# A change to a kernel

A Trainium2 kernel in raw Bass for eight cores. Each change is traced through the code before it is run; then its result is given, and at the end why.

## The inputs

From the reference program:

~~~python
D_MODEL = 1024
BATCH = 1
SEQ = 1024
DEPTH = 1
D_MIX = D_MODEL
ATTN_HEADS = 8
HEAD_DIM = 64
D_ATTN = ATTN_HEADS * HEAD_DIM
D_CONV = D_MIX - D_ATTN
CONV_GROUPS = 8
CONV_K = 31
DILATED_PATTERNS = ((128, 1), (512, 4), (2048, 16))
BLK = 128
D_FF = 2816
D_IN = 3 * D_ATTN + 2 * D_CONV
EPS = 1e-6
kernel_name = "hybrid_dilated_attn_conformer_conv_macaron"
_drawn_inputs = setup_inputs
def setup_inputs(seed: int = 0) -> dict:
    key = jax.random.key(seed)
    ks = jax.random.split(key, 20)
    L = DEPTH
    def nrm(k, shape, scale):
        return jax.random.normal(k, shape, jnp.float32) * scale
    def gain(k, shape):
        return 1.0 + 0.02 * jax.random.normal(k, shape, jnp.float32)
    return {
        "x": jax.random.normal(ks[0], (BATCH, SEQ, D_MODEL), jnp.float32),
        "ffn1_norm": gain(ks[1], (L, D_MODEL)),
        "ffn1_w_gate": nrm(ks[2], (L, D_MODEL, D_FF), D_MODEL ** -0.5),
        "ffn1_w_up": nrm(ks[3], (L, D_MODEL, D_FF), D_MODEL ** -0.5),
        "ffn1_w_down": nrm(ks[4], (L, D_FF, D_MODEL), D_FF ** -0.5),
        "mix_norm": gain(ks[5], (L, D_MODEL)),
        "w_in": nrm(ks[6], (L, D_MODEL, D_IN), D_MODEL ** -0.5),
        "q_norm": gain(ks[7], (L, HEAD_DIM)),
        "k_norm": gain(ks[8], (L, HEAD_DIM)),
        "conv_w": nrm(ks[9], (L, CONV_K, D_CONV), CONV_K ** -0.5),
        "conv_b": nrm(ks[10], (L, D_CONV), 0.02),
        "conv_ln_g": gain(ks[11], (L, D_CONV)),
        "conv_ln_b": nrm(ks[12], (L, D_CONV), 0.02),
        "w_out": nrm(ks[13], (L, D_MIX, D_MODEL), D_MIX ** -0.5),
        "ffn2_norm": gain(ks[14], (L, D_MODEL)),
        "ffn2_w_gate": nrm(ks[15], (L, D_MODEL, D_FF), D_MODEL ** -0.5),
        "ffn2_w_up": nrm(ks[16], (L, D_MODEL, D_FF), D_MODEL ** -0.5),
        "ffn2_w_down": nrm(ks[17], (L, D_FF, D_MODEL), D_FF ** -0.5),
    }
def setup_inputs(seed=0):
    import zlib
    import numpy as np
    out = dict(_drawn_inputs(seed))
    spreads = {}
    factors = {'ffn1_norm': 6.081,
     'mix_norm': 5.854,
     'q_norm': 8.0,
     'k_norm': 8.0,
     'conv_b': 29.312,
     'conv_ln_g': 47.432,
     'conv_ln_b': 56.912,
     'ffn2_norm': 7.826}
    for name, (base, spread) in spreads.items():
        noise = np.random.default_rng([zlib.crc32(name.encode()), seed]).standard_normal(out[name].shape)
        drawn = base * np.exp(spread * noise) if base else spread * noise
        out[name] = __import__('jax').numpy.asarray(drawn.astype(out[name].dtype))
    for name, factor in factors.items():
        out[name] = (out[name] * factor).astype(out[name].dtype)
    return out
~~~

## The kernel

This version passes the check below. Parts that the changes do not touch are left out, as marked.

~~~python
import concourse.bass as bass
from concourse import mybir
from contextlib import ExitStack
F32 = mybir.dt.float32
F32R = mybir.dt.float32r
ALU = mybir.AluOpType
ACT = mybir.ActivationFunctionType
AX = mybir.AxisListType
SBUF = 16512
P = 128
CORES = 8
D = 1024
SEQ = 1024
DT = D // P
FF = 2816
FT = FF // P
CHUNKS = FT // 2
HEADS, DH = 8, 64
PAIRS = HEADS // 2
# ... lines 20 to 23 left out
NQ = P
# ... lines 25 to 39 left out
UNIT = 1024
# ... lines 41 to 46 left out
U_WO = U_V + 4
U_FFN2 = U_WO + DT
UNITS = U_FFN2 + 6 * CHUNKS
WO_ORDER = [4, 5, 6, 0, 1, 7, 2, 3]
def gate_up_unit(c, j):
    return U_FFN2 + (j if c == 0 else 6 * c - 2 + j)
# ... lines 53 to 93 left out
def block_hi_order():
    order = [("front", 0), ("front", 1), ("back", 0), ("back", 1), ("unit", 2), ("unit", 3), ("unit", 4), ("unit", 5), ("key", X_T2),
             ("half", 0), ("key", X_T1), ("half", 1), ("pair", PLAIN), ("s12", PLAIN), ("s34", PLAIN), ("key", X_T3), ("key", X_T4),
             ("a22", PLAIN)]
    for k in range(PLAIN, FT):
        new = k + 1 < FT
        order += [("pair", k + 1), ("a22", k + 1)] if new else []
        order += [("half", k - 1)]
        order += [("s12", k + 1), ("s34", k + 1)] if new else [("half", k)]
    return {block: n + 1 for n, block in enumerate(order)}
def block_lo_order():
    order = [("front", 0), ("front", 1), ("back", 0), ("back", 1), ("unit", 2), ("unit", 3), ("unit", 4), ("unit", 5), ("half", 0),
             ("half", 1), ("key", X_T2), ("pair", PLAIN), ("s12", PLAIN), ("key", X_T1), ("s34", PLAIN), ("key", X_T3), ("key", X_T4),
             ("a22", PLAIN)]
    for k in range(PLAIN, FT):
        if k + 1 < FT:
            order += [("pair", k + 1), ("s12", k + 1), ("s34", k + 1), ("a22", k + 1), ("half", k - 1)]
        else:
            order += [("half", k - 1), ("half", k)]
# ... lines 113 to 115 left out
RAW_BASE = [16 * CHUNKS] * 2 + [16 + 32 * (CHUNKS - 1)] * 2 + [32 * len(range(i, FT, 3)) for i in range(3)] + [0] * 7
def half_done(j):
    c, h = divmod(j, 2)
    return 16 * (c + 1) if c in (0, CHUNKS - 1) else 16 * c + 8 * h + 8
# ... lines 120 to 136 left out
RING = [(U_FFN2 - U_CONV - IN_PLACE + i) % RAW for i in range(RAW)]
RAW_FIRST = [R_TMP, R_AHEAD, R_AHEAD + 1, R_H, RING[0], RING[1], R_H + 1, RING[2], RING[3]]
RAW_CYCLE = [R_TMP, R_H + 2, R_H + 3, R_AHEAD, R_H + 4, R_AHEAD + 1, R_H, RING[0], RING[1], R_H + 1, RING[2], RING[3]]
def slot_tables():
    raw, split = [], []
    for n in range(UNITS):
        m = n - U_FFN2
# ... lines 144 to 147 left out
            raw.append(R_PLACE + n - U_CONV if n < U_CONV + IN_PLACE else (n - U_CONV - IN_PLACE) % RAW)
            split.append((SPLIT_ORDER if n < U_Q else LATER_ORDER)[(n - U_CONV) % SPLIT])
        else:
            first = len(RAW_FIRST)
            raw.append(RAW_FIRST[m] if m < first else RAW_CYCLE[(m - first) % len(RAW_CYCLE)])
            split.append(FREED_ORDER[m % SPLIT_SLOTS])
    return raw, split
RAW_OF, SPLIT_OF = slot_tables()
HEAD_STEPS = [("probs", 0), ("probs", 1), ("weights", U_WO + 4), ("probs", 2), ("weights", U_WO + 5), ("probs", 3),
              ("weights", U_WO + 6), ("weights", U_WO + 7), ("head", 0), ("head", 1), ("weights", U_FFN2), ("head", 2), ("head", 3),
# ... lines 158 to 165 stand in the diff
    return U_Q <= n < U_WO + 4
C_G = {"ffn1": 0, "proj": 8, "ffn2": 16}
C_CW = 24
C_CB = C_CW + 4 * TAPS
C_LG = C_CB + 4
C_LB = C_LG + 4
C_QG = C_LB + 4
C_KG = C_QG + 1
C_N = C_KG + 1
S_NORM, S_ROWS, S_Q, S_K, S_N3, S_MAX, S_SUM, S_INV = 0, 6, 16, 24, 72, 80, 88, 96
S_N = 104
def build(nc, xT, stream, smalls, cols_in, ident_in, table_in, out):
    ctx = ExitStack()
    with ctx:
# ... lines 180 to 200 left out
        sm = at(210848, "sm", [P, S_N])
# ... lines 202 to 204 left out
        ident = at(211360, "ident", [P, P])
# ... lines 206 to 215 left out
        qh = at(98560, "qh", [P, PAIRS, NQ], F32R)
        wh = at(101376, "wh", [P, SPLIT, UNIT], F32R)
        mh = at(134144, "mh", [P, DT, NQ], F32R)
        wl = at(138240, "wl", [P, SPLIT, UNIT], F32R)
        ml = at(171008, "ml", [P, DT, NQ], F32R)
        ql = at(175104, "ql", [P, PAIRS, NQ], F32R)
        y = at(177152, "y", [P, 4, NQ])
        ahead = at(88576, "ahead", [P, AHEAD, UNIT])
        silu_out = at(201728, "silu_out", [P, 4, NQ])
        ps = ctx.enter_context(nc.psum_tensor("ps", [P, 8, 512], F32))
# ... lines 226 to 253 left out
        def split_buf(n, hi):
            s = SPLIT_OF[n]
            if s < SPLIT:
                return (wh if hi else wl)[:, s, :]
            s -= SPLIT
            if s < KH_FREED:
                return flat(kh if hi else kl, 0, UNIT, s * UNIT)
            return flat(xh if hi else xl, 0, UNIT, (s - KH_FREED) * UNIT)
# ... lines 262 to 265 left out
        def key_out(b, hi):
            skip = KT * P - KEYS if b == KT - 1 else 0
            return (kh if hi else kl)[:, :, KOFF[b] + skip:KOFF[b] + P]
# ... lines 269 to 273 left out
        def value_out(i, hi):
            buf = xh if hi else xl
# ... lines 276 to 278 left out
        def value(p, i, hi):
            buf = xh if hi else xl
            return buf[:, 4, p * P:(p + 1) * P] if i == KT - 1 else buf[:, p, i * P:(i + 1) * P]
        def pair_probs(p, hi):
            if p % 2 == 0:
                return flat(xh if hi else xl, 4, 2 * KW, ATT)
            return flat(kh if hi else kl, 0, 2 * KW, PAIRS * KEYS - 2 * KW)
        def turned_probs(n, hi):
            return pair_probs(n // 2, hi).rearrange("p (b e k) -> p b e k", e=2, k=P)[:, :, n % 2, :]
# ... lines 288 to 291 left out
        def score_bank(n):
            return 2 if n % 2 == 0 else 0
        def gated_hi(k, t):
            return kh[:, k % 4, th(t)]
        def gated_lo(k, t):
            return kl[:, k % 4, th(t)]
        STAT_BANK = {"ffn1": 4, "proj": 6}
        SCALE_BANK = {"ffn1": (5, 6), "proj": (7, 6)}
        TAP_BANK = 7
        def gain_in(d):
# ... lines 302 to 307 stand in the diff
        x_in = [[sem(f"x_in{t}_{d}") for d in range(4)] for t in range(2)]
        g_in = sem("g_in")
        c_in = sem("c_in")
        table_there = sem("table_there")
        front_in = [sem(f"front_in{n}") for n in range(2)]
        block_hi = sem("block_hi")
        block_lo = sem("block_lo")
        sums = sem("sums")
        t_raw = sem("t_raw")
        t1_diff = sem("t1_diff")
# ... lines 318 to 327 left out
        norms = {ph: {k: sem(f"{ph}_{k}") for k in
                      ("sq", "acc", "stat", "root", "inv", "kept", "spread", "scale", "along", "hi", "lo0", "lo1")}
# ... lines 330 to 347 left out
        qs = {k: sem(f"q_{k}") for k in ("done", "sq", "sum", "root", "inv", "tok", "turn", "gain", "hi", "lo")}
        ks = {k: sem(f"k_{k}") for k in ("done", "sq", "sum", "root", "inv", "tok", "turn", "hi", "lo")}
        ln = {k: sem(f"ln_{k}") for k in ("mean", "cent", "sq", "var", "root", "inv", "scaled", "out", "hi", "lo")}
# ... lines 351 to 367 left out
        n3 = {k: sem(f"n3_{k}") for k in ("res", "sq", "sum", "root", "inv", "turn", "hi", "lo")}
        f2 = {k: sem(f"f2_{k}") for k in ("gu", "silu", "mul", "turn", "hi", "lo", "down")}
# ... lines 370 to 374 left out
        def wait_lo(eng, n):
            eng.wait_ge(w_lo[owner(n)], sum(owner(m) == owner(n) for m in range(U_CONV, n + 1)))
        def wait_raw(eng, n):
            eng.wait_ge(raw_in[RAW_OF[n]], RAW_BASE[RAW_OF[n]] + 16 * sum(RAW_OF[m] == RAW_OF[n] for m in range(U_CONV, n + 1)))
        def wait_used(eng, n):
# ... lines 380 to 392 left out
            else:
                for c in range(CHUNKS):
                    for j in range(4):
                        if gate_up_unit(c, j) == n:
                            eng.wait_ge(f2["gu"], 4 * c + j + 1)
                    for f in range(2):
                        if down_unit(c, f) == n:
                            eng.wait_ge(f2["down"], 2 * c + f + 1)
# ... lines 401 to 421 left out
        def _(sp):
            def load_unit(n):
# ... lines 424 to 426 left out
                elif RAW_OF[n] == R_TMP:
                    sp.wait_ge(ks["sum"], KT)
                    sp.wait_ge(qs["lo"], 1)
# ... lines 430 to 465 left out
            for t in range(2):
# ... lines 467 to 471 left out
                if t == 0:
                    sp.dma_start(cols[:, :], cols_in).then_inc(c_in, 16)
                    sp.dma_start(ident[:, :], ident_in).then_inc(c_in, 16)
# ... lines 475 to 503 left out
        def _(pool):
            def lo_part(n):
                pool.wait_ge(w_hi, n - U_CONV + 1)
                pool.tensor_tensor(split_buf(n, False), raw_buf(n), split_buf(n, True).bitcast(F32),
                                   ALU.subtract).then_inc(w_lo["pool"], 1)
            for k in range(PLAIN):
                for t in range(2):
                    pool.wait_ge(norms["ffn1"]["along"], t + 1)
                    pool.wait_ge(g_silu[t], k + 1)
                    pool.tensor_tensor(tmp[:, t, :], tmp[:, t, :], along[:, t, :], ALU.mult).then_inc(g_scaled[t], 1)
            def sigmoid_scaled(p):
                pool.wait_ge(norms["proj"]["along"], 1)
                pool.wait_ge(sig_done, p + 1)
                pool.tensor_tensor(tmp[:, p % 2, 0:CONV], tmp[:, p % 2, 0:CONV], along[:, 0, C0:HALF], ALU.mult).then_inc(sig_scaled, 1)
# ... lines 518 to 535 left out
        def _(act):
            def hi_part(n):
                wait_raw(act, n)
                before = last_before(SPLIT_OF, n)
                if before is not None:
                    wait_used(act, before)
                elif SPLIT_OF[n] > SPLIT:
                    act.wait_ge(o_done, PAIRS)
                elif n >= U_FFN2:
                    act.wait_ge(s_done, HEADS)
                elif n < U_CONV + IN_PLACE:
                    wait_product(act, FT - 2, ("P2", "P7")[n - U_CONV])
                elif n < U_CONV + 6:
                    wait_product(act, FT - 1, "P4")
                else:
                    act.wait_ge(down_done, half_done(FT - 3) if n == U_CONV + 6 else 16 * CHUNKS)
                nc.scalar.activation(split_buf(n, True), raw_buf(n), ACT.Copy).then_inc(w_hi, 1)
# ... lines 553 to 618 left out
            def half_hi(j):
                act.wait_ge(raw_in[LANE_HALF + j % 3], 32 * (j // 3 + 1))
                nc.scalar.activation(two(bh, half_slot(j)), two(br, half_slot(j)), ACT.Copy).then_inc(block_hi, 1)
            def turned_hi_x(i, done):
# ... lines 623 to 627 left out
                nc.scalar.activation(xoh[:, i, :, :].rearrange("p a n -> p (a n)"), xraw[:, i, :, :].rearrange("p a n -> p (a n)"),
                                     ACT.Copy).then_inc(block_hi, 1)
            def unit_hi(n):
# ... lines 631 to 633 left out
                else:
                    act.wait_ge(norms["ffn1"]["scale"], 2)
                    wait_up_in(act, 2)
                nc.scalar.activation(two(bh, UNIT_SLOT[n]), two(br, UNIT_SLOT[n]), ACT.Copy).then_inc(block_hi, 1)
# ... lines 638 to 674 left out
            for k in range(PLAIN, FT):
# ... lines 676 to 681 left out
                nc.scalar.activation(tmp[:, 0, :], ps[:, product_bank(k, "P1"), 0:HALF], ACT.Copy).then_inc(p1_read, 1)
# ... lines 683 to 693 left out
                for t in (1, 0):
                    act.wait_ge(g_scaled[t], 2 * k - PLAIN + 1)
                    nc.scalar.activation(tmp[:, t, :], tmp[:, t, :], ACT.Silu).then_inc(g_silu[t], 1)
# ... lines 697 to 699 left out
                nc.scalar.activation(kh[:, k % 4, :], kraw[:, k % 4, :], ACT.Copy).then_inc(act_hi, 1)
# ... lines 701 to 731 left out
            nc.scalar.activation(hq[:, :], flat(ps, 4, D), ACT.Copy).then_inc(hq_ready, 1)
# ... lines 733 to 739 left out
            def k_square(b):
# ... lines 741 to 745 left out
                nc.scalar.activation(flat(tmp, 0, ATT), ps[:, K_BANKS[b], :], ACT.Square,
                                     scale=sm[:, row_column(b):row_column(b) + 1]).then_inc(ks["sq"], 1)
            def k_root(b):
                act.wait_ge(ks["sum"], b + 1)
                nc.scalar.activation(sm[:, k_columns(b)], sm[:, k_columns(b)], ACT.Sqrt, bias=eps_col[:, 0:1],
                                     scale=1.0 / DH).then_inc(ks["root"], 1)
            def k_hi(b):
                act.wait_ge(ks["turn"], b + 1)
                nc.scalar.activation(key_out(b, True), key_turned(b), ACT.Copy, scale=consts[:, C_KG:C_KG + 1]).then_inc(ks["hi"], 1)
            def v_out(n):
# ... lines 756 to 758 left out
                nc.scalar.activation(value_out(i, True), ps[rows, V_BANKS[n], :].rearrange("p (a n) -> p a n", n=P),
                                     ACT.Copy, scale=sm[rows, row_column(i):row_column(i) + 1]).then_inc(v_hi, 1)
            def exponent(n):
                act.wait_ge(s_masked, n + 1)
                nc.scalar.activation(probs(n), probs(n), ACT.Exp, bias=sm[:, S_MAX + n:S_MAX + n + 1], scale=-1.0,
                                     accum_out=sm[:, S_SUM + n:S_SUM + n + 1]).then_inc(s_exp, 1)
# ... lines 765 to 768 left out
            nc.scalar.activation(flat(tmp, 2, ATT), ps[:, 4, :], ACT.Square, scale=sm[:, S_ROWS + KT:S_ROWS + KT + 1]).then_inc(qs["sq"], 1)
# ... lines 770 to 774 left out
            nc.scalar.activation(sm[:, S_Q:S_Q + HEADS], sm[:, S_Q:S_Q + HEADS], ACT.Sqrt, bias=eps_col[:, 0:1],
                                 scale=1.0 / DH).then_inc(qs["root"], 1)
# ... lines 777 to 779 left out
            nc.scalar.activation(qh[:, :, :].rearrange("p a n -> p (a n)"), flat(tmp, 2, ATT), ACT.Copy).then_inc(qs["hi"], 1)
# ... lines 781 to 794 left out
            hi_part(U_WO)
# ... lines 796 to 798 left out
            hi_part(U_WO + 1)
# ... lines 800 to 802 left out
            hi_part(U_WO + 2)
            hi_part(U_WO + 3)
            v_out(1)
            act.wait_ge(ln["scaled"], 4)
            for k in range(4):
                nc.scalar.activation(y[:, k, :], y[:, k, :], ACT.Silu, bias=consts[:, C_LB + k:C_LB + k + 1]).then_inc(ln["out"], 1)
            act.wait_ge(ln["out"], 4)
            nc.scalar.activation(mh[:, 4:8, :], y[:, :, :], ACT.Copy).then_inc(ln["hi"], 1)
# ... lines 811 to 817 left out
            def probs_hi(n):
# ... lines 819 to 821 left out
                nc.scalar.activation(turned_probs(n, True), turned_out(n), ACT.Copy).then_inc(pt_hi, 1)
            def head_hi(n):
# ... lines 824 to 826 left out
                nc.scalar.activation(mh[rows, p, :], ps[rows, 6 + p % 2, e * P:(e + 1) * P], ACT.Copy).then_inc(o_hi, 1)
            for step, n in HEAD_STEPS:
                {"probs": probs_hi, "head": head_hi, "weights": hi_part}[step](n)
            def gain_hi(d):
                act.wait_ge(n3["turn"], d // 4 + 1)
                if d % 4 >= 2:
                    act.wait_ge(n3["lo"], d - 1)
                g = C_G["ffn2"] + d
                nc.scalar.activation(mh[:, gain_place(d), :], gain_in(d), ACT.Copy, scale=consts[:, g:g + 1]).then_inc(n3["hi"], 1)
            for n in range(AFTER_HEADS, AFTER_HEADS + 3):
                hi_part(n)
            for c in range(2):
                if c:
                    hi_part(AFTER_HEADS + 3)
# ... lines 841 to 843 left out
                if c:
                    act.wait_ge(n3["sq"], 1)
                nc.scalar.activation(silu_out[:, :, :].rearrange("p a n -> p (a n)"), hq[:, c * 512:(c + 1) * 512], ACT.Square,
                                     accum_out=sm[:, S_N3 + c:S_N3 + c + 1]).then_inc(n3["sq"], 1)
            act.wait_ge(n3["sum"], 1)
            nc.scalar.activation(sm[:, S_N3 + 3:S_N3 + 4], sm[:, S_N3 + 2:S_N3 + 3], ACT.Sqrt, bias=eps_col[:, 0:1],
                                 scale=1.0 / D).then_inc(n3["root"], 1)
            def turned_hi(c):
                act.wait_ge(f2["turn"], c + 1)
                if c >= 2:
# ... lines 854 to 860 stand in the diff
                act.wait_ge(n3["inv"], 1)
                if c >= 2:
                    act.wait_ge(f2["mul"], c - 1)
                nc.scalar.activation(silu_out[:, 2 * (c % 2):2 * (c % 2) + 2, :].rearrange("p a n -> p (a n)"),
                                     ps[:, c % 2, 0:256], ACT.Silu, scale=sm[:, S_N3 + 4:S_N3 + 5]).then_inc(f2["silu"], 1)
# ... lines 866 to 871 stand in the diff
                if lo_by_pool(n):
                    return
                dve.wait_ge(w_hi, n - U_CONV + 1)
                nc.vector.tensor_tensor(split_buf(n, False), raw_buf(n), split_buf(n, True).bitcast(F32),
                                        ALU.subtract).then_inc(w_lo["dve"], 1)
            def inverse(ph, t):
                m = norms[ph]
                c = slice(3 * t, 3 * t + 3) if ph == "ffn1" or t == 0 else slice(S_ROWS + 2, S_ROWS + KT + 1)
                dve.wait_ge(m["root"], t + 1)
                nc.vector.reciprocal(sm[:, c], sm[:, c]).then_inc(m["inv"], 1)
                if ph == "ffn1":
                    dve.wait_ge(m["inv"], t + 1)
                    nc.vector.scalar_tensor_tensor(out=sm[:, c], in0=ps[:, STAT_BANK[ph], c], scalar=0.0, in1=sm[:, c],
                                                   op0=ALU.is_gt, op1=ALU.mult).then_inc(m["kept"], 1)
            def norm_lo(ph, t, d):
                m, g = norms[ph], C_G[ph] + d
                dve.wait_ge(m["hi"], 8 * t + d + 1)
                out_hi = x_plain(d, t, True) if ph == "ffn1" else xh[:, d, th(t)]
                out_lo = x_plain(d, t, False) if ph == "ffn1" else xl[:, d, th(t)]
                nc.vector.scalar_tensor_tensor(out=out_lo, in0=h[:, d, th(t)], scalar=consts[:, g:g + 1],
                                               in1=out_hi.bitcast(F32), op0=ALU.mult, op1=ALU.subtract).then_inc(m[f"lo{t}"], 1)
            nc.vector.memset(eps_col[:, 0:1], EPS).then_inc(const_ready, 1)
            nc.vector.memset(ones[:, :], 1.0 / ATT).then_inc(const_ready, 1)
            for n in range(2):
                s = UNIT_SLOT[n]
                dve.wait_ge(block_hi, HI["front", n])
                nc.vector.tensor_tensor(bl[:, s, :], br[:, s, :], bh[:, s, :].bitcast(F32), ALU.subtract).then_inc(block_lo, 1)
            dve.wait_ge(g_in, 16)
            for d in range(DT):
                if d == 4:
                    for n in range(2):
                        s = UNIT_SLOT[n] + 1
                        dve.wait_ge(block_hi, HI["back", n])
                        nc.vector.tensor_tensor(bl[:, s, :], br[:, s, :], bh[:, s, :].bitcast(F32), ALU.subtract).then_inc(block_lo, 1)
# ... lines 906 to 910 left out
            for n in (2, 3):
                s = UNIT_SLOT[n]
                dve.wait_ge(block_hi, HI["unit", n])
                nc.vector.tensor_tensor(two(bl, s), two(br, s), two(bh, s).bitcast(F32), ALU.subtract).then_inc(block_lo, 1)
            inverse("ffn1", 0)
            nc.vector.tensor_scalar(negqg[:, :], consts[:, C_QG:C_QG + 1], -(DH ** -0.5), None, ALU.mult)
            def scaled_gate(k, t):
# ... lines 918 to 921 left out
                nc.vector.tensor_tensor(tmp[:, t, :], ps[:, 2 * t, 0:HALF], along[:, t, :], ALU.mult).then_inc(g_read[t], 1)
            def gate_product(k, t):
# ... lines 924 to 927 left out
                nc.vector.tensor_tensor(tmp[:, 2 + t, :], tmp[:, t, :], ps[:, 2 * t + 1, 0:HALF], ALU.mult).then_inc(u_read[t], 1)
            def gated_rest(k, t):
                dve.wait_ge(act_hi, 2 * k + t + 1)
                nc.vector.tensor_tensor(gated_lo(k, t), tmp[:, 2 + t, :], gated_hi(k, t).bitcast(F32), ALU.subtract).then_inc(act_lo, 1)
            def add_down(q):
                c, d, t = DOWN_ORDER[q]
                dve.wait_ge(down_done, q + 1)
                nc.vector.scalar_tensor_tensor(out=h[:, d, th(t)], in0=ps[:, 4 + q % 4, 0:HALF], scalar=0.5, in1=h[:, d, th(t)],
                                               op0=ALU.mult, op1=ALU.add).then_inc(down_added, 1)
            def key_difference():
                nc.vector.tensor_tensor(xraw[:, X_T1, :, :], h[:, 0:4, th(1)], h[:, 0:4, th(0)], ALU.subtract).then_inc(t1_diff, 1)
            def key_gain():
                dve.wait_ge(t1_diff, 1)
                for d in range(4):
                    g = C_G["ffn1"] + d
                    nc.vector.tensor_scalar(xraw[:, X_T1, d, :], xraw[:, X_T1, d, :], consts[:, g:g + 1], None, ALU.mult).then_inc(t_raw, 1)
            def key_sum(i, minus, first, t):
                for d in range(4):
                    g = C_G["ffn1"] + first + d
                    dve.wait_ge(t_raw, (0 if i == X_T2 else 4) + d + 1)
                    nc.vector.scalar_tensor_tensor(out=xraw[:, i, d, :], in0=h[:, first + d, th(t)], scalar=consts[:, g:g + 1],
                                                   in1=xraw[:, minus, d, :], op0=ALU.mult, op1=ALU.subtract).then_inc(t_raw, 1)
            def key_lo(i):
                dve.wait_ge(block_hi, HI["key", i])
                dve.wait_ge(t_raw, 16)
                nc.vector.tensor_tensor(xol[:, i, :, :].rearrange("p a n -> p (a n)"), xraw[:, i, :, :].rearrange("p a n -> p (a n)"),
                                        xoh[:, i, :, :].rearrange("p a n -> p (a n)").bitcast(F32), ALU.subtract).then_inc(block_lo, 1)
            def s1_s2(k):
# ... lines 956 to 964 left out
                nc.vector.tensor_tensor(s2, s1, a11, ALU.subtract).then_inc(sums, 1)
            def s3_s4(k):
# ... lines 967 to 970 left out
                nc.vector.tensor_tensor(s3, a21[:, k % 2, :], a11, ALU.subtract).then_inc(sums, 1)
                dve.wait_ge(sums, 4 * (k - PLAIN) + 2)
                nc.vector.tensor_tensor(s4, a12, s2, ALU.subtract).then_inc(sums, 1)
            def pair_lo(k):
# ... lines 975 to 977 left out
                nc.vector.tensor_tensor(two(bl, s), two(br, s), two(bh, s).bitcast(F32), ALU.subtract).then_inc(block_lo, 1)
            def a22_lo(k):
# ... lines 980 to 982 left out
                nc.vector.tensor_tensor(bl[:, s, :], br[:, s, :], bh[:, s, :].bitcast(F32), ALU.subtract).then_inc(block_lo, 1)
            def sums_lo(k, group):
# ... lines 985 to 987 left out
                nc.vector.tensor_tensor(two(bl, s), two(br, s), two(bh, s).bitcast(F32), ALU.subtract).then_inc(block_lo, 1)
            def half_lo(j):
                s = half_slot(j)
                dve.wait_ge(block_hi, HI["half", j])
                nc.vector.tensor_tensor(two(bl, s), two(br, s), two(bh, s).bitcast(F32), ALU.subtract).then_inc(block_lo, 1)
            def act_rest(k):
                dve.wait_ge(act_hi, PLAIN + k + 1)
                nc.vector.tensor_tensor(kl[:, k % 4, :], kraw[:, k % 4, :], kh[:, k % 4, :].bitcast(F32), ALU.subtract).then_inc(act_lo, 1)
            def unit_lo(n):
                slot = UNIT_SLOT[n]
                dve.wait_ge(block_hi, HI["unit", n])
                nc.vector.tensor_tensor(two(bl, slot), two(br, slot), two(bh, slot).bitcast(F32), ALU.subtract).then_inc(block_lo, 1)
# ... lines 1000 to 1045 left out
            for k in range(PLAIN, FT):
# ... lines 1047 to 1074 left out
                nc.vector.tensor_tensor(far_gate, far_gate, along[:, 1, :], ALU.mult).then_inc(g_scaled[1], 1)
# ... lines 1076 to 1082 left out
                nc.vector.tensor_tensor(near_gate, near_gate, along[:, 0, :], ALU.mult).then_inc(g_scaled[0], 1)
# ... lines 1084 to 1091 left out
                nc.vector.tensor_tensor(near_gate, near_gate, along[:, 0, :], ALU.mult).then_inc(g_scaled[0], 1)
                wait_read(dve, k, "U1")
                nc.vector.tensor_tensor(far_up, far_up, along[:, 1, :], ALU.mult).then_inc(g_scaled[1], 1)
# ... lines 1095 to 1110 left out
                nc.vector.tensor_tensor(kraw[:, k % 4, :], flat(tmp, 0, KEYS), flat(tmp, 2, KEYS), ALU.mult).then_inc(gate_done, 1)
# ... lines 1112 to 1132 left out
            def conv_gate(p):
# ... lines 1134 to 1137 left out
                nc.vector.tensor_tensor(tmp[:, p % 2, 0:CONV], ps[:, 2 * (p % 2), 0:CONV], along[:, 0, C0:HALF], ALU.mult).then_inc(cg_read, 1)
# ... lines 1139 to 1142 left out
            def query_norm():
                dve.wait_ge(qs["root"], 1)
                nc.vector.reciprocal(sm[:, S_Q:S_Q + HEADS], sm[:, S_Q:S_Q + HEADS]).then_inc(qs["inv"], 1)
                dve.wait_ge(qs["inv"], 1)
                nc.vector.tensor_scalar(sm[:, S_Q:S_Q + HEADS], sm[:, S_Q:S_Q + HEADS], sm[:, S_ROWS + KT:S_ROWS + KT + 1], None,
                                        ALU.mult).then_inc(qs["inv"], 1)
                dve.wait_ge(qs["inv"], 2)
                nc.vector.tensor_tensor(qtok[:, :].rearrange("p (a n) -> p a n", n=DH), ps[:, 4, :].rearrange("p (a n) -> p a n", n=DH),
                                        sm[:, S_Q:S_Q + HEADS].unsqueeze(2).to_broadcast([P, HEADS, DH]), ALU.mult).then_inc(qs["tok"], 1)
# ... lines 1152 to 1155 left out
            def key_norm(b):
                dve.wait_ge(ks["root"], b + 1)
                nc.vector.reciprocal(sm[:, k_columns(b)], sm[:, k_columns(b)]).then_inc(ks["inv"], 1)
                dve.wait_ge(ks["inv"], 2 * b + 1)
                nc.vector.tensor_scalar(sm[:, k_columns(b)], sm[:, k_columns(b)], sm[:, row_column(b):row_column(b) + 1], None,
                                        ALU.mult).then_inc(ks["inv"], 1)
# ... lines 1162 to 1164 left out
                if b == 5:
                    dve.wait_ge(ks["turn"], 1)
                nc.vector.tensor_tensor(key_tile(b).rearrange("p (a n) -> p a n", n=DH),
                                        ps[:, K_BANKS[b], :].rearrange("p (a n) -> p a n", n=DH),
                                        sm[:, k_columns(b)].unsqueeze(2).to_broadcast([P, HEADS, DH]), ALU.mult).then_inc(ks["tok"], 1)
            def key_rest(b):
                dve.wait_ge(ks["hi"], b + 1)
                nc.vector.scalar_tensor_tensor(out=key_out(b, False), in0=key_turned(b), scalar=consts[:, C_KG:C_KG + 1],
                                               in1=key_out(b, True).bitcast(F32), op0=ALU.mult, op1=ALU.subtract).then_inc(ks["lo"], 1)
            def linear_unit(p):
# ... lines 1175 to 1178 left out
                nc.vector.tensor_tensor(spread[:, (p % 2) * CONV:(p % 2 + 1) * CONV], tmp[:, p % 2, 0:CONV], ps[:, 2 * (p % 2) + 1, 0:CONV],
                                        ALU.mult).then_inc(glu_done, 1)
# ... lines 1181 to 1194 left out
            for p in range(PAIRS):
# ... lines 1196 to 1198 left out
                for k in range(TAPS):
# ... lines 1200 to 1204 left out
                    if k < 2:
                        if p:
                            dve.wait_ge(tap_done, base)
                        nc.vector.tensor_scalar(total, src, w, consts[:, C_CB + p:C_CB + p + 1] if k == 0 else None,
                                                ALU.mult, *((ALU.add,) if k == 0 else ())).then_inc(tap_done, 1)
                    else:
                        dve.wait_ge(tap_done, base + k - 1)
                        nc.vector.scalar_tensor_tensor(out=y[:, p, :] if k == TAPS - 1 else total, in0=src, scalar=w, in1=total,
                                                       op0=ALU.mult, op1=ALU.add).then_inc(tap_done, 1)
                dve.wait_ge(tap_done, base + TAPS)
                nc.vector.tensor_tensor(y[:, p, :], y[:, p, :], ps[:, TAP_BANK, NQ:2 * NQ], ALU.add).then_inc(tap_done, 1)
            def v_rest(n):
# ... lines 1217 to 1219 left out
                nc.vector.scalar_tensor_tensor(out=value_out(i, False), in0=ps[rows, V_BANKS[n], :].rearrange("p (a n) -> p a n", n=P),
                                               scalar=sm[rows, row_column(i):row_column(i) + 1], in1=value_out(i, True).bitcast(F32),
                                               op0=ALU.mult, op1=ALU.subtract).then_inc(v_lo, 1)
            def masked(n):
                dve.wait_ge(s_done, n + 1)
                if n >= 4:
                    dve.wait_ge(ks["turn"], KT)
                nc.vector.tensor_tensor_reduce(probs(n), flat(ps, score_bank(n), KEYS), table(), 1.0, 3e38, ALU.add, ALU.min,
                                               sm[:, S_MAX + n:S_MAX + n + 1]).then_inc(s_masked, 1)
            def normalised(n):
                dve.wait_ge(s_exp, n + 1)
                nc.vector.reciprocal(sm[:, S_INV + n:S_INV + n + 1], sm[:, S_SUM + n:S_SUM + n + 1]).then_inc(s_inv, 1)
                dve.wait_ge(s_inv, n + 1)
                nc.vector.tensor_scalar(probs(n), probs(n), sm[:, S_INV + n:S_INV + n + 1], None, ALU.mult).then_inc(s_normed, 1)
# ... lines 1234 to 1239 left out
            dve.wait_ge(qs["turn"], 1)
            nc.vector.tensor_scalar(flat(tmp, 2, ATT), ps[:, 5, :], negqg[:, 0:1], None, ALU.mult).then_inc(qs["gain"], 1)
            key_norm(1)
            dve.wait_ge(ln["mean"], 1)
            nc.vector.tensor_tensor(y[:, :, :], y[:, :, :], ps[:, 7, 0:P].unsqueeze(1).to_broadcast([P, 4, P]), ALU.subtract).then_inc(ln["cent"], 1)
            key_sums(2)
            dve.wait_ge(qs["hi"], 1)
            nc.vector.tensor_tensor(ql[:, :, :].rearrange("p a n -> p (a n)"), flat(tmp, 2, ATT),
                                    qh[:, :, :].rearrange("p a n -> p (a n)").bitcast(F32), ALU.subtract).then_inc(qs["lo"], 1)
# ... lines 1249 to 1257 left out
            for k in range(4):
                nc.vector.scalar_tensor_tensor(out=y[:, k, :], in0=y[:, k, :], scalar=consts[:, C_LG + k:C_LG + k + 1], in1=rstd[:, :],
                                               op0=ALU.mult, op1=ALU.mult).then_inc(ln["scaled"], 1)
# ... lines 1261 to 1271 left out
            for n in range(4):
                softmax(2 * n)
                softmax(2 * n + 1)
                if n == 0:
                    dve.wait_ge(ln["hi"], 1)
                    nc.vector.tensor_tensor(ml[:, 4:8, :], y[:, :, :], mh[:, 4:8, :].bitcast(F32), ALU.subtract).then_inc(ln["lo"], 1)
                if n < 2:
                    v_rest(n + 3)
            normalised(HEADS - 1)
            v_rest(5)
            def probs_lo(n):
                dve.wait_ge(pt_hi, n + 1)
                nc.vector.tensor_tensor(turned_probs(n, False), turned_out(n), turned_probs(n, True).bitcast(F32),
                                        ALU.subtract).then_inc(pt_lo, 1)
            def head_lo(n):
                p, e = n // 2, n % 2
                rows = slice(DH * e, DH * e + DH)
# ... lines 1289 to 1308 stand in the diff
                nc.vector.scalar_tensor_tensor(out=ml[:, gain_place(d), :], in0=gain_in(d), scalar=consts[:, g:g + 1],
                                               in1=mh[:, gain_place(d), :].bitcast(F32),
                                               op0=ALU.mult, op1=ALU.subtract).then_inc(n3["lo"], 1)
            dve.wait_ge(n3["sq"], 2)
            nc.vector.tensor_tensor(sm[:, S_N3 + 2:S_N3 + 3], sm[:, S_N3:S_N3 + 1], sm[:, S_N3 + 1:S_N3 + 2], ALU.add).then_inc(n3["sum"], 1)
            lo_part(AFTER_HEADS + 3)
            dve.wait_ge(n3["root"], 1)
            nc.vector.reciprocal(sm[:, S_N3 + 4:S_N3 + 5], sm[:, S_N3 + 3:S_N3 + 4]).then_inc(n3["inv"], 1)
            def turned_lo(c):
                s = slice(2 * (c % 2), 2 * (c % 2) + 2)
# ... lines 1319 to 1325 stand in the diff
                dve.wait_ge(f2["silu"], c + 1)
                if c >= 2:
                    dve.wait_ge(f2["turn"], c - 1)
                nc.vector.scalar_tensor_tensor(out=y[:, s, :].rearrange("p a n -> p (a n)"), in0=ps[:, c % 2, 256:512],
                                               scalar=sm[:, S_N3 + 4:S_N3 + 5], in1=silu_out[:, s, :].rearrange("p a n -> p (a n)"),
                                               op0=ALU.mult, op1=ALU.mult).then_inc(f2["mul"], 1)
# ... lines 1332 to 1337 stand in the diff
                                               op0=ALU.mult, op1=ALU.add).then_inc(out_ready, 1)
        @block.tensor
        def _(pe):
            def three(o, lhs_hi, lhs_lo, rhs_hi, rhs_lo, start, stop):
                nc.tensor.matmul(o, lhs_hi, rhs_hi, start=start, stop=False)
                nc.tensor.matmul(o, lhs_hi, rhs_lo, start=False, stop=False)
                return nc.tensor.matmul(o, lhs_lo, rhs_hi, start=False, stop=stop)
            def norm_stats(ph, t):
                m, bank = norms[ph], STAT_BANK[ph]
                pe.wait_ge(m["acc"], 7 * (t + 1))
# ... lines 1348 to 1355 left out
            def norm_scales(ph, t):
                m = norms[ph]
                pe.wait_ge(m["spread"], t + 1)
                for b, o in enumerate(BOFF):
                    mm = nc.tensor.transpose(ps[:, SCALE_BANK[ph][t], o:o + P], (spread1 if ph == "ffn1" else spread)[:, t * 384 + b * P:t * 384 + (b + 1) * P], ident[:, :])
                mm.then_inc(m["scale"], 1)
            def column(bank, n, keys, midway=None):
                width = keys.stop - keys.start
                for d in range(DT):
# ... lines 1365 to 1367 left out
                    mm = three(ps[:, bank, 0:width], split_buf(n, True)[:, c], split_buf(n, False)[:, c], xh[:, d, keys], xl[:, d, keys],
                               d == 0, d == DT - 1)
                return mm
            def plain(n, t, d):
                s = slice(d % 4 * P, (d % 4 + 1) * P)
                slot = UNIT_SLOT[n] + d // 4
                return three(ps[:, 2 * t + n % 2, 0:HALF], bh[:, slot, s], bl[:, slot, s], x_plain(d, t, True), x_plain(d, t, False),
                             d == 0, d == DT - 1)
            pe.wait_ge(block_lo, LO["front", 1])
            for t in range(2):
                for d in range(DT):
                    if t == 0 and d == DT // 2:
                        pe.wait_ge(block_lo, LO["back", 1])
                    pe.wait_ge(norms["ffn1"][f"lo{t}"], d + 1)
# ... lines 1382 to 1416 left out
            def down(q):
                c, d, t = DOWN_ORDER[q]
                j, s = 2 * c + d // 4, slice(d % 4 * P, (d % 4 + 1) * P)
                pe.wait_ge(block_lo, LO["half", j])
                if c == 0:
                    pe.wait_ge(act_lo, 3 + t)
                else:
                    pe.wait_ge(act_lo, PLAIN + 2 * c + 2)
                if q >= 4:
                    pe.wait_ge(down_added, q - 3)
                for f in range(2):
                    slot = half_slot(j) + f
                    mm = three(ps[:, 4 + q % 4, 0:HALF], bh[:, slot, s], bl[:, slot, s], gated_hi(2 * c + f, t), gated_lo(2 * c + f, t),
                               f == 0, f == 1)
                mm.then_inc(down_done, 1)
# ... lines 1432 to 1474 left out
            for p in range(PAIRS):
# ... lines 1476 to 1479 left out
                if p == 0:
                    for d in range(DT):
# ... lines 1482 to 1488 left out
                        if d == 2:
                            pe.wait_ge(down_added, 16 * CHUNKS)
# ... lines 1491 to 1531 left out
            def k_turn(b):
# ... lines 1533 to 1535 left out
                if b == 5:
                    pe.wait_ge(ks["lo"], 1)
                for p in range(PAIRS):
                    mm = nc.tensor.transpose(ps[:, TURNED_BANKS[b], p * P:(p + 1) * P], key_tile(b)[:, p * P:(p + 1) * P], ident[:, :])
                mm.then_inc(ks["turn"], 1)
            everything = range(DT)
# ... lines 1542 to 1546 left out
            mm.then_inc(qs["turn"], 1)
# ... lines 1548 to 1561 left out
            def v_tile(n, ds=everything):
# ... lines 1563 to 1565 left out
                if n == 1:
                    pe.wait_ge(ks["lo"], 2)
# ... lines 1568 to 1579 left out
            def scores(p):
                pe.wait_ge(qs["lo"], 1)
                pe.wait_ge(ks["lo"], KT)
# ... lines 1583 to 1609 left out
            def turn(n):
# ... lines 1611 to 1630 left out
            def project_out(i, halves=(0, 1)):
                m, n = WO_ORDER[i], U_WO + i
                wait_lo(pe, n)
                if m >= 4:
                    pe.wait_ge(ln["lo"], 1)
                else:
                    pe.wait_ge(o_lo, 2 * (m + 1))
                if i == 0:
                    pe.wait_ge(ks["lo"], KT)
                for c in halves:
                    s = slice(c * 512, (c + 1) * 512)
                    mm = three(ps[:, 4 + c, :], mh[:, m, :], ml[:, m, :], split_buf(n, True)[:, s], split_buf(n, False)[:, s],
# ... lines 1643 to 1647 left out
            turn(0)
            turn(1)
            project_out(0)
            turn(2)
            project_out(1)
            turn(3)
# ... lines 1654 to 1656 left out
            turn(4)
            turn(5)
            project_out(3)
            turn(6)
            def turn_residual(c):
                pe.wait_ge(pt_lo, HEADS)
                pe.wait_ge(n3["res"], c + 1)
                for d in range(4 * c, 4 * c + 4):
                    mm = nc.tensor.transpose(gain_in(d), hq[:, d * P:(d + 1) * P], ident[:, :])
                mm.then_inc(n3["turn"], 1)
            project_out(4)
            turn(7)
# ... lines 1669 to 1677 left out
            def gate_up(c, ds):
                for d in ds:
                    if c == 0:
                        pe.wait_ge(n3["lo"], d + 1)
                    n, s = gate_up_unit(c, d // 2), slice((d % 2) * 512, (d % 2 + 1) * 512)
                    if d % 2 == 0:
                        wait_lo(pe, n)
                    i = gain_place(d)
                    mm = three(ps[:, c % 2, :], mh[:, i, :], ml[:, i, :], split_buf(n, True)[:, s], split_buf(n, False)[:, s], d == 0, d == DT - 1)
                    if d % 2:
                        mm.then_inc(f2["gu"], 1)
            def turn_gated(c):
                pe.wait_ge(f2["mul"], c + 1)
                if c >= 2:
                    pe.wait_ge(f2["lo"], c - 1)
# ... lines 1693 to 1709 stand in the diff
                    gate_up(c, range(2))
                    turn_residual(1)
                    gate_up(c, range(2, 4))
                else:
                    gate_up(c, range(4))
                    turn_gated(c - 1)
# ... lines 1716 to 1722 stand in the diff
    import concourse.bacc as bacc
    from concourse.bass_utils import run_bass_kernel_spmd
    w = {k: np.asarray(v) for k, v in inputs.items()}
    def columns(m):
        return m.reshape(DT, P, -1, P).transpose(2, 1, 0, 3).reshape(-1, P, UNIT)
    def rows(m):
        return m.reshape(DT // 2, 2, P, ATT).transpose(0, 2, 1, 3).reshape(DT // 2, P, UNIT)
    w_in = w["w_in"][0]
    g, u, d = columns(w["ffn1_w_gate"][0]), columns(w["ffn1_w_up"][0]), w["ffn1_w_down"][0].reshape(FT, P, UNIT)
    units = [x for c in range(CHUNKS) for x in (g[2 * c], u[2 * c], g[2 * c + 1], u[2 * c + 1], d[2 * c], d[2 * c + 1])]
# ... lines 1733 to 1740 left out
    gate, up, down = w["ffn2_w_gate"][0], w["ffn2_w_up"][0], w["ffn2_w_down"][0].reshape(FT, P, UNIT)
    for c in range(CHUNKS):
        both = np.concatenate([gate[:, 256 * c:256 * c + 256], up[:, 256 * c:256 * c + 256]], axis=1)
        units += list(rows(both))
        if c:
            units += [down[2 * c - 2], down[2 * c - 1]]
    units += [down[FT - 2], down[FT - 1]]
# ... lines 1748 to 1757 left out
    ident = np.eye(P, dtype=np.float32)
    x = w["x"][0]
    maps, queries = [], []
    for core in range(CORES):
# ... lines 1762 to 1774 left out
        count = sum(((pos[None, :] >= 0) & (dist >= 0) & (dist <= window) & (dist % step == 0)).astype(int)
                    for window, step in ((128, 1), (512, 4), (2048, 16)))
        table = np.where(count > 0, -np.log(np.maximum(count, 1)), -NEG).astype(np.float32)
        arrays = {"xT": xc.T.reshape(DT, P, KEYS).transpose(1, 0, 2), "stream": stream, "smalls": smalls, "cols": cols, "ident": ident,
# ... lines 1779 to 1787 left out
    for core in range(CORES):
        res[0, queries[core]] = r.results[core]["out"]
    return res
~~~

## The check

Each version is built for the chip and then run in the instruction-level simulator with its race detector on. The run must end, and the outputs must be finite and agree with the reference within bounds. A version can fail by a data race, a semaphore race, a deadlock, NaN or inf, wrong values, a read of memory that it has not written, or a refusal by the build. The simulator fills memory that was never written with NaN and refuses most reads of bytes that still belong to an earlier tile. The race detector takes semaphore waits and drains, with what follows from them, as order. Queue order serves between TensorE's matmuls and transposes, except in the row-tile case below; on another engine it does not order a compute instruction's write after an earlier compute instruction's read, whatever the distance. It also counts as data races, when nothing orders them, two engines on one PSUM bank and 32-partition quadrant, reads included; two matmuls from different row tiles of one tiling mode into one bank and quadrant; and two Pool instructions in which different Q7 cores both read or both write the same 16 partitions, the cores being counted from each operand's start partition. A wait on an engine's compute instruction covers its earlier compute instructions. Most reads of SBUF or PSUM bytes last written under another tensor's name are refused, padding included.

## Change 1, to the kernel above

~~~diff
--- before.py
+++ after.py
@@ -158,8 +158,8 @@
               ("probs", 4), ("probs", 5), ("weights", U_FFN2 + 1), ("probs", 6), ("weights", U_FFN2 + 2), ("probs", 7),
               ("weights", U_FFN2 + 3), ("head", 4), ("head", 5), ("weights", U_FFN2 + 4), ("weights", U_FFN2 + 5), ("head", 6), ("head", 7)]
 AFTER_HEADS, BEFORE_FUNCTION = U_FFN2 + 6, U_FFN2 + 10
-BEFORE_SILU = [10, 13, 20, 28] + [min(6 * c + 11, 6 * CHUNKS) for c in range(4, CHUNKS)]
-BEFORE_TURN = [11, 18, 25, 32] + [min(6 * c + 14, 6 * CHUNKS) for c in range(4, CHUNKS)]
+BEFORE_SILU = [10, 13, 20, 28, 35, 39] + [min(6 * c + 7, 6 * CHUNKS) for c in range(6, CHUNKS)]
+BEFORE_TURN = [11, 18, 25, 32, 38, 42] + [min(6 * c + 9, 6 * CHUNKS) for c in range(6, CHUNKS)]
 def last_before(table, n):
     return max((m for m in range(n) if table[m] == table[n]), default=None)
 def lo_by_pool(n):
@@ -302,6 +302,10 @@
             return ps[:, (2, 6)[d // 4] + d % 2, (d % 4 // 2) * P:(d % 4 // 2 + 1) * P]
         def gain_place(d):
             return (d + 4) % DT
+        def last_half(f, up):
+            return ps[:, 4 + f, P * up:P * (up + 1)]
+        def last_turned(f):
+            return ps[:, 2 + f, 0:P]
         V_BANKS = (7, 0, 7, 6, 7, 6)
         K_BANKS = (0, 1, 2, 3, 6, 4)
         TURNED_BANKS = (5, 0, 1, 2, 3, 5)
@@ -854,7 +858,7 @@
                     act.wait_ge(f2["down"], 2 * (c - 1))
                 nc.scalar.activation(qh[:, 2 * (c % 2):2 * (c % 2) + 2, :].rearrange("p a n -> p (a n)"),
                                      ps[:, 2 + c % 2, 0:256], ACT.Copy).then_inc(f2["hi"], 1)
-            for c in range(CHUNKS):
+            for c in range(CHUNKS - 1):
                 for n in units_before_silu(c):
                     hi_part(n)
                 act.wait_ge(f2["gu"], 4 * c + 4)
@@ -866,6 +870,16 @@
                 for n in units_before_turn(c):
                     hi_part(n)
                 turned_hi(c)
+            for n in range(U_FFN2 + BEFORE_TURN[CHUNKS - 2], UNITS):
+                hi_part(n)
+            act.wait_ge(f2["mul"], CHUNKS - 2)
+            for f in range(2):
+                act.wait_ge(f2["gu"], 4 * (CHUNKS - 1) + f + 1)
+                nc.scalar.activation(silu_out[:, f, :], last_half(f, 0), ACT.Silu, scale=sm[:, S_N3 + 4:S_N3 + 5]).then_inc(f2["silu"], 1)
+                act.wait_ge(f2["turn"], CHUNKS + f)
+                if f == 0:
+                    act.wait_ge(f2["down"], 2 * (CHUNKS - 2))
+                nc.scalar.activation(qh[:, f, :], last_turned(f), ACT.Copy).then_inc(f2["hi"], 1)
         @block.vector
         def _(dve):
             def lo_part(n):
@@ -1289,20 +1303,20 @@
                 dve.wait_ge(o_hi, 2 * p + 2)
                 nc.vector.tensor_tensor(ml[rows, p, :], ps[rows, 6 + p % 2, e * P:(e + 1) * P], mh[rows, p, :].bitcast(F32),
                                         ALU.subtract).then_inc(o_lo, 1)
-            for step, n in HEAD_STEPS:
+            for step, n in HEAD_STEPS[:-3] + HEAD_STEPS[-2:] + HEAD_STEPS[-3:-2]:
                 {"probs": probs_lo, "head": head_lo, "weights": lo_part}[step](n)
             dve.wait_ge(hq_ready, 1)
             def residual(c):
                 dve.wait_ge(wo_half, c + 1)
                 s = slice(c * 512, (c + 1) * 512)
                 nc.vector.tensor_tensor(hq[:, s], ps[:, 4 + c, :], hq[:, s], ALU.add).then_inc(n3["res"], 1)
+            residual(0)
             lo_part(AFTER_HEADS)
-            residual(0)
-            lo_part(AFTER_HEADS + 1)
             for d in range(DT):
                 if d == 2:
                     residual(1)
                 if d == 4:
+                    lo_part(AFTER_HEADS + 1)
                     lo_part(AFTER_HEADS + 2)
                 dve.wait_ge(n3["hi"], d + 1)
                 g = C_G["ffn2"] + d
@@ -1319,7 +1333,7 @@
                 dve.wait_ge(f2["hi"], c + 1)
                 nc.vector.tensor_tensor(ql[:, s, :].rearrange("p a n -> p (a n)"), ps[:, 2 + c % 2, 0:256],
                                         qh[:, s, :].rearrange("p a n -> p (a n)").bitcast(F32), ALU.subtract).then_inc(f2["lo"], 1)
-            for c in range(CHUNKS):
+            for c in range(CHUNKS - 1):
                 for n in units_before_silu(c):
                     lo_part(n)
                 s = slice(2 * (c % 2), 2 * (c % 2) + 2)
@@ -1332,6 +1346,15 @@
                 for n in units_before_turn(c):
                     lo_part(n)
                 turned_lo(c)
+            for n in range(U_FFN2 + BEFORE_TURN[CHUNKS - 2], UNITS):
+                lo_part(n)
+            dve.wait_ge(f2["turn"], CHUNKS - 2)
+            for f in range(2):
+                dve.wait_ge(f2["silu"], CHUNKS + f)
+                nc.vector.scalar_tensor_tensor(out=y[:, f, :], in0=last_half(f, 1), scalar=sm[:, S_N3 + 4:S_N3 + 5], in1=silu_out[:, f, :],
+                                               op0=ALU.mult, op1=ALU.mult).then_inc(f2["mul"], 1)
+                dve.wait_ge(f2["hi"], CHUNKS + f)
+                nc.vector.tensor_tensor(ql[:, f, :], last_turned(f), qh[:, f, :].bitcast(F32), ALU.subtract).then_inc(f2["lo"], 1)
             for c in range(2):
                 dve.wait_ge(f2["down"], 2 * CHUNKS - 1 + c)
                 nc.vector.scalar_tensor_tensor(out=hq[:, c * 512:(c + 1) * 512], in0=ps[:, 6 + c, :], scalar=0.5, in1=hq[:, c * 512:(c + 1) * 512],
@@ -1693,17 +1716,37 @@
                 for f in range(2):
                     mm = nc.tensor.transpose(ps[:, 2 + c % 2, f * P:(f + 1) * P], y[:, 2 * (c % 2) + f, :], ident[:, :])
                 mm.then_inc(f2["turn"], 1)
+            def gate_up_half(f, ds):
+                c = CHUNKS - 1
+                for d in ds:
+                    n = gate_up_unit(c, d // 2)
+                    if d % 2 == 0:
+                        wait_lo(pe, n)
+                    i = gain_place(d)
+                    hi, lo = (split_buf(n, high)[:, (d % 2) * 512:(d % 2 + 1) * 512].rearrange("p (a n) -> p a n", n=2 * P)[:, :, f * P:(f + 1) * P]
+                              for high in (True, False))
+                    mm = three(ps[:, 4 + f, 0:2 * P].rearrange("p (a n) -> p a n", n=P), mh[:, i, :], ml[:, i, :], hi, lo,
+                               d == 0, d == DT - 1)
+                if ds[-1] == DT - 1:
+                    mm.then_inc(f2["gu"], 1)
+            def turn_gated_half(f):
+                pe.wait_ge(f2["mul"], CHUNKS + f)
+                pe.wait_ge(f2["lo"], CHUNKS - 2 + f)
+                nc.tensor.transpose(last_turned(f), y[:, f, :], ident[:, :]).then_inc(f2["turn"], 1)
             def down(c):
-                pe.wait_ge(f2["lo"], c + 1)
                 last = c == CHUNKS - 1
-                for half, f in ((0, 0), (0, 1), (1, 0), (1, 1)) if last else ((0, 0), (1, 0), (0, 1), (1, 1)):
+                if not last:
+                    pe.wait_ge(f2["lo"], c + 1)
+                for half, f in ((0, 0), (1, 0), (0, 1), (1, 1)):
+                    if last:
+                        pe.wait_ge(f2["lo"], CHUNKS + f)
                     n, s = down_unit(c, f), slice(half * 512, (half + 1) * 512)
                     wait_lo(pe, n)
                     mm = three(ps[:, 6 + half, :], qh[:, 2 * (c % 2) + f, :], ql[:, 2 * (c % 2) + f, :],
                                split_buf(n, True)[:, s], split_buf(n, False)[:, s], c == 0 and f == 0, last and f == 1)
                     if (f if last else half) == 1:
                         mm.then_inc(f2["down"], 1)
-            for c in range(CHUNKS):
+            for c in range(CHUNKS - 1):
                 if c >= 2:
                     pe.wait_ge(f2["mul"], c - 1)
                 if c == 0:
@@ -1716,7 +1759,14 @@
                 gate_up(c, range(4, DT))
                 if c:
                     down(c - 1)
-            turn_gated(CHUNKS - 1)
+            pe.wait_ge(f2["mul"], CHUNKS - 2)
+            gate_up_half(0, everything)
+            turn_gated(CHUNKS - 2)
+            gate_up_half(1, range(6))
+            turn_gated_half(0)
+            gate_up_half(1, range(6, DT))
+            down(CHUNKS - 2)
+            turn_gated_half(1)
             down(CHUNKS - 1)
 def kernel(**inputs):
     import numpy as np
~~~

### Trace

1. Hunks in order.
   - BEFORE_SILU and BEFORE_TURN get new schedules from c=4 on.
   - `last_half` names ps banks 4 and 5, and `last_turned` names banks 2 and 3.
   - The ACT loop stops at CHUNKS-1. Its tail does the remaining hi parts, then per f a Silu into silu_out[:, f] and a copy into qh[:, f].
   - DVE HEAD_STEPS order: heads 6 and 7 come before weights U_FFN2+5. `residual(0)` precedes `lo_part(AFTER_HEADS)`, and `lo_part(AFTER_HEADS + 1)` moves to d==4.
   - The DVE tail mirrors ACT: y[:, f] and ql[:, f].
   - PE: `gate_up_half`, `turn_gated_half`, a reordered last `down`, and a new tail order.

2. Schedules, as offsets from U_FFN2. CHUNKS=11. The host stream and `gate_up_unit` put gate/up(0) at 0..3 and, for c from 1 on, gate/up(c) at 6c-2..6c+1, down(c) at 6c+8 and 6c+9, down(10) at 64 and 65, and UNITS at 66. SILU becomes 10,13,20,28,35,39,43,49,55,61,66. TURN becomes 11,18,25,32,38,42,45,51,57,63,66. Interleaved they never fall, so hi and lo parts stay in ascending order and the w_hi and w_lo counts hold. The bodies of `units_before_silu` and `units_before_turn` are left out. The tail starts at 63, where TURN[9] ends.

3. Is the look-ahead now too short for PE? Silu(c) waits gu 4c+4, which needs units below 6c+2: c=5 needs 32 (has 39), c=6 38 (43), c=9 56 (61). Turn(c) needs the first two units of gate/up(c+1), that is below 6c+6: c=5 36 (42), c=6 42 (45), c=8 54 (57). For c=9, `turn_gated(CHUNKS - 2)` now follows `gate_up_half(0, everything)`, so all of 58..61 are needed, below 62, and TURN[9] is 63. Enough by one unit.

4. Does the look-ahead run too far instead? Values are equal to the old ones at c=4 (35, 38) and smaller at c=5 to c=9 (39 against 41, 42 against 44, 43 against 47). The tail's hi parts 63..65 come after turned_hi(9). wh spans 101376 to 134144, 32768 bytes, which is at most 8 slots of 4096. `split_buf` adds the freed kh and xh slots, and the exact SPLIT_SLOTS is not printed. With at least 8 slots the earlier owner of 65 is unit 57 or lower, released by down(8), f=1, at down 18. down(8) was issued in PE's c=9 trip, before turn 10. The raw ring has 12 places, so unit 65 reuses 53's, whose lo part DVE made long before. No cycle is seen.

5. Could `wait_used` ask for gu 43 or 44, which no longer exist? Only an owner among 60 and 61 would ask, and no later unit within at most 65 reuses those slots with eight or more slots. The question closes on `FREED_ORDER[m % SPLIT_SLOTS]`.

6. DVE reorder near the heads. The last three steps were weights 5, head 6, head 7, and the slices give head 6, head 7, weights 5. `head_lo(6)` waits o_hi 8. ACT's order is unchanged: hi 5, head 6, head 7. PE's head matmuls need pt_lo and value splits, not unit 5. Unit 5 is first read by gate_up(1). `lo_by_pool` ends at U_WO+4, so all FFN2 lo parts belong to DVE and their order 4, 5, 6, 7, 8 is preserved.

7. `residual(0)` first: it waits wo_half 1, which rests on project_out and o_lo 8, both without unit 6. Bank 4 was written by PE and is covered by wo_half; hq is covered by `hq_ready`. lo 7 at d==4: ACT issues hi 6..8 before its gain steps, so w_hi is met. The first reader of lo 7 is gate_up(1), after n3 lo 8. Raw place RING[2] of unit 7 is next wanted by unit 19. `gain_hi(6)` waits n3 lo 5, which follows lo 7 and lo 8 on DVE, and those wait only on ACT work already issued. No loop.

8. gate_up_half shapes. A row half of 512 is gate 256 then up 256. The view with n=256, sliced f*128..f*128+128, gives [P,2,128]: the gate columns of tile f and its up columns. Output ps[:, 4+f, 0:256] has the same shape, 1 KiB in one bank. `last_half(f,0)` is gate and `last_half(f,1)` is up. start at d=0, stop at d=7. For f=1 the group is split 0..5 and 6..7 with a transpose into bank 2 between; first_mm there clears only bank 2's bits, as the Trainium skill's PSUM page defines the zero region, so bank 5 keeps accumulating.

9. Banks 4 and 5: who read them before? `residual(0)` and `residual(1)` on DVE. PE passed `pe.wait_ge(n3["res"], c + 1)` for both in turn_residual. The ACT copy into hq came before hq_ready. PE then writes bank 5 while ACT and DVE read bank 4, and DVE reads bank 4 only after silu 11. No collision.

10. gu: chunks 0..9 give 40. half 0 with everything[-1]=7 gives 41. half 1's range(6) ends at 5 and gives none, and range(6,8) gives 42. ACT waits 41 and 42. silu: 10, then 11, 12; DVE waits CHUNKS+f = 11, 12. mul: 11, 12; PE waits the same. turn: 10, then 11, 12; ACT waits 11, 12. hi and lo: 11, 12; DVE and `down` wait those.

11. Buffer reuse.
   - silu_out[:, 0:2] was last read by mul(8), count 9, and ACT waits mul 9.
   - y[:, 0:2] was last read by turn_gated(8), count 9, and DVE waits turn 9. turn_gated(9) reads y[:, 2:4].
   - qh[:, 0:2] was read by down(8), and ACT waits down 18. DVE's own read of it precedes lo 9, which down(8) awaited.
   - ql[:, f] is written after hi 11, which follows ACT's down 18 wait.
   - Bank 2 was last read by turned_lo(8), and half 0 waits lo 9. Bank 3 by turned_lo(9), and half 1 waits lo 10. ACT's reads of both precede those lo steps through hi.

12. Does the tail deadlock? PE: half 0 → gu 41; turn_gated(9) needs mul 10, lo 8. ACT: turned_hi(9), hi 63..65, silu 11. DVE: turned_lo(9), lo 63..65, mul 11. PE: six steps of half 1, then turn 11. ACT gives hi 11 (down 18 already met), DVE lo 11. PE ends half 1 with gu 42 and needs nothing more. down(9) needs lo 10 and units 62, 63, present. silu 12, mul 12, turn 12, hi 12, lo 12, then down(10). It runs to the end.

13. Last down: order (0,0),(1,0),(0,1),(1,1), increments on f==1, so 21 after half 0 is complete and 22 after half 1. The final DVE step waits 21 then 22, reading bank 6 while PE writes bank 7. It reads qh[:, 2*(10%2)+f] = qh[:, f], as written. Stop at f=1 is right. The f=1 pair comes after lo 12 through `pe.wait_ge(f2["lo"], CHUNKS + f)`.

14. Operand legality: the stt takes in0 from PSUM, in1 and the scalar from SBUF, one PSUM tensor. The subtraction does likewise. All start at partition 0. The transpose of y is 128 by 128 in fp32 as before.

15. Weighing. No fault was found. The riskiest new access is the early reuse of qh[:, 0] and bank 2 while down(9) is pending, closed by `act.wait_ge(f2["down"], 2 * (CHUNKS - 2))` and the lo 9 wait. What stays uncertain is the left-out unit ranges and slot counts. The forecast is a pass.

Verdict before the run: it passes the check (chance of passing: 90 in 100).

### Result

The version passed the check.

## Why change 1 passed

A near version failed with a data race:

~~~text
PsumBankConflict: PSUM bank conflict (core 0): Activation READ(ps) and the earlier PE WRITE(ps) both use PSUM bank 0, partitions 0-31, and nothing orders them: the earlier instruction is PE instruction #4145 and engine Activation is only synchronized with PE instructions through #4127.
Prior Instruction I-9276 :  PE Matmult out=[dt.float32@ps_set+256:[[4096, 128], [1, 256]]] in=[dt.float32r@kh_60_set+640:[[2816, 128], [256, 2], [1, 128]], dt.float32r@ml_85_set+128:[[1024, 128], [1, 128]]] start_tensor_calc=False stop_tensor_calc=False tile_size=(128, 128) tile_position=(0, 0) 
[cut]
~~~

From that version to this one:

~~~diff
--- before.py
+++ after.py
@@ -304,8 +304,7 @@
             return (d + 4) % DT
         def last_half(f, up):
-            o = 2 * P * f + P * up
-            return ps[:, (CHUNKS - 1) % 2, o:o + P]
+            return ps[:, 4 + f, P * up:P * (up + 1)]
         def last_turned(f):
-            return ps[:, 2 + (CHUNKS - 1) % 2, f * P:(f + 1) * P]
+            return ps[:, 2 + f, 0:P]
         V_BANKS = (7, 0, 7, 6, 7, 6)
         K_BANKS = (0, 1, 2, 3, 6, 4)
@@ -1727,5 +1726,5 @@
                     hi, lo = (split_buf(n, high)[:, (d % 2) * 512:(d % 2 + 1) * 512].rearrange("p (a n) -> p a n", n=2 * P)[:, :, f * P:(f + 1) * P]
                               for high in (True, False))
-                    mm = three(ps[:, c % 2, 2 * P * f:2 * P * (f + 1)].rearrange("p (a n) -> p a n", n=P), mh[:, i, :], ml[:, i, :], hi, lo,
+                    mm = three(ps[:, 4 + f, 0:2 * P].rearrange("p (a n) -> p a n", n=P), mh[:, i, :], ml[:, i, :], hi, lo,
                                d == 0, d == DT - 1)
                 if ds[-1] == DT - 1:
@@ -1733,6 +1732,5 @@
             def turn_gated_half(f):
                 pe.wait_ge(f2["mul"], CHUNKS + f)
-                if f == 0:
-                    pe.wait_ge(f2["lo"], CHUNKS - 2)
+                pe.wait_ge(f2["lo"], CHUNKS - 2 + f)
                 nc.tensor.transpose(last_turned(f), y[:, f, :], ident[:, :]).then_inc(f2["turn"], 1)
             def down(c):
~~~

The easiest place to break is the overlap in the tail. After `gate_up_half(0, everything)` raises gu to 41, ACT's Silu and then DVE's multiply read half 0, while PE continues with `gate_up_half(1, range(6))`. PE waits for mul 11 only in `turn_gated_half(0)`, after those six steps, so only separate banks keep them apart. `return ps[:, 4 + f, P * up:P * (up + 1)]` and the matching output `ps[:, 4 + f, 0:2 * P]` put half 0 in bank 4 and half 1 in bank 5.

The near version put both halves in bank `(CHUNKS - 1) % 2` = 0, at columns 0 to 255 and 256 to 511. Its message names a PE write at `ps_set+256` against an Activation read of bank 0. The operands `kh_60_set+640` (512 + 128) and `ml_85_set+128` (place 1) fit f = 1, d = 5, third product of `three`: the last matmul before `turn_gated_half(0)`. The reader is the f = 0 Silu. The 18 instructions between #4127 and #4145 are six steps of three matmuls, so #4127 is the last transpose of `turn_gated(CHUNKS - 2)`, which `turned_hi(CHUNKS - 2)` awaits. The next ACT read of bank 0 is that Silu, and the f = 1 Silu waits for gu 42. Disjoint columns do not help: the check's bank rule and the Trainium skill's PSUM page both go by bank and 32-partition quadrant. DVE's multiply had the same exposure there (not run separately). Earlier users of banks 4 and 5 are closed by the `n3["res"]` waits and `hq_ready`.

On a chip. No chip run of this version is shown, and a pass in the simulator leaves that open.

The trace in hindsight. The forecast was right. Step 9 decided it: "PE then writes bank 5 while ACT and DVE read bank 4" is exactly the overlap that the near version got wrong in bank 0. Step 15 ranked the reuse of `qh[:, 0]` and bank 2 as riskier, although that place was not the one that failed. Steps 2, 4 and 5 leaned on left-out unit ranges, `wait_used` lines and a slot count of at least 8, and step 7 on the unprinted place of the `gain_hi` calls; the pass settles those for the simulator.

To carry over. When a tail is split so that PE computes the second half while ACT and DVE read the first, check that the halves lie in different PSUM banks or 32-partition quadrants, or that PE waits for the readers before its first write; disjoint columns of one bank and quadrant are not enough.
